# A change to a kernel

A Trainium2 kernel in raw Bass. Each change is traced through the code before it is run; then its result is given, and at the end why.

## The inputs

From the reference program:

~~~python
D_MODEL = 1024
BATCH = 1
SEQ = 2048
DEPTH = 1
DEC_BATCH = 1
DEC_SEQ = 64
PAST_LEN = 1024
CHUNK = 64
A_HEADS = 6
A_HEAD_DIM = 64
A_WIDTH = A_HEADS * A_HEAD_DIM
A_PAST_CHUNKS = 8
A_PAST_ROWS = A_PAST_CHUNKS * CHUNK
A_BAND = A_PAST_ROWS + CHUNK
A_REL_MIN = -(CHUNK - 1)
A_REL_MAX = 128
A_REL_SIZE = A_REL_MAX - A_REL_MIN + 1
ATT_SCALE = A_HEAD_DIM ** -0.5
B_HEADS = 6
B_HEAD_DIM = 64
B_WIDTH = B_HEADS * B_HEAD_DIM
B_GROUPS = 2
B_HPG = B_HEADS // B_GROUPS
B_STATE = 128
B_CONV = 4
B_CONV_DIM = B_WIDTH + 2 * B_GROUPS * B_STATE
SSD_CHUNK = 128
C_GROUPS = 4
C_GROUP_DIM = 64
C_WIDTH = C_GROUPS * C_GROUP_DIM
C_CHUNK = 128
D_MIX = A_WIDTH + B_WIDTH + C_WIDTH
IN_SIZES = (A_WIDTH, A_WIDTH, A_WIDTH, B_WIDTH, B_CONV_DIM, B_HEADS, C_WIDTH, C_WIDTH)
N_IN = 3 * A_WIDTH + B_WIDTH + B_CONV_DIM + B_HEADS + 2 * C_WIDTH
D_FF = 2816
FFN_CONV = 3
DN_ALPHA = (2 * DEPTH) ** 0.25
DN_BETA = (8 * DEPTH) ** -0.25
LN_EPS = 1e-5
RMS_EPS = 1e-5
~~~

The reference program's inputs, by name, type and shape:

~~~text
x_prompt: float32 [1, 2048, 1024]
x_sample: float32 [1, 64, 1024]
cache_attn_k: float32 [1, 1, 512, 6, 64]
cache_attn_v: float32 [1, 1, 512, 6, 64]
state_ssm: float32 [1, 1, 6, 64, 128]
state_ssm_conv: float32 [1, 1, 3, 896]
state_ffn_conv: float32 [1, 1, 2, 5632]
ln_in_g: float32 [1024]
ln_in_b: float32 [1024]
w_in: float32 [1, 1024, 2950]
attn_rel_bias: float32 [1, 6, 192]
ssm_conv_w: float32 [1, 4, 896]
ssm_conv_b: float32 [1, 896]
ssm_dt_bias: float32 [1, 6]
ssm_a_log: float32 [1, 6]
ssm_d: float32 [1, 6]
gmlp_w: float32 [1, 4, 128, 128]
gmlp_b: float32 [1, 4, 128]
mix_norm_g: float32 [1, 1024]
w_out: float32 [1, 1024, 1024]
ln1_g: float32 [1, 1024]
ln1_b: float32 [1, 1024]
ffn_w_in: float32 [1, 1024, 5632]
ffn_conv_w: float32 [1, 3, 5632]
ffn_conv_b: float32 [1, 5632]
ffn_w_out: float32 [1, 2816, 1024]
ln2_g: float32 [1, 1024]
ln2_b: float32 [1, 1024]
~~~

## The kernel

This version passes the check below. Parts that the changes do not touch are left out, as marked.

~~~python
from contextlib import ExitStack
import concourse.bass as bass
from concourse import mybir
F32 = mybir.dt.float32
F32R = mybir.dt.float32r
ALU = mybir.AluOpType
ACT = mybir.ActivationFunctionType
AX_X = mybir.AxisListType.X
P = 128
D = 1024
KD = D // P
SEQ = 2048
NSMP = 64
ROWS = SEQ + NSMP
NT = SEQ // P
# ... lines 16 to 24 left out
DFF = 2816
KF = DFF // P
# ... lines 27 to 34 left out
def wait_if(eng, sem, value):
    if not isinstance(value, int) or value > 0:
        eng.wait_ge(sem, value)
def alone(eng):
    eng.nop(nofuse=True)
def tile_rows(t):
    if isinstance(t, int):
        return slice(t * P, t * P + (NSMP if t == NT else P))
# ... lines 43 to 49 stand in the diff
        return self.ctx.enter_context(self.nc.sbuf_tensor(f"{self.stage}_{name}", shape, dt))
    def ps(self, name, shape):
        return self.ctx.enter_context(self.nc.psum_tensor(f"{self.stage}_{name}", shape, F32))
    def sem(self, name):
        return self.nc.alloc_semaphore(f"{self.stage}_{name}")
# ... lines 55 to 60 left out
def make_identity(pool, ident, zero_done, ident_done):
    pool.memset(ident[:], 0.0).then_inc(zero_done, 1)
    pool.wait_ge(zero_done, 1)
    pool.affine_select(out=ident[:], in_=ident[:], compare_op=ALU.not_equal, fill=1.0, base=0,
# ... lines 65 to 71 stand in the diff
        w_raw = m.sb("w_raw", [P, KD, NW])
        w_hi, w_lo = m.sb("w_hi", [P, KD, NW], F32R), m.sb("w_lo", [P, KD, NW], F32R)
# ... lines 74 to 84 left out
        w_hi_done, w_lo_done = m.sem("w_hi_done"), m.sem("w_lo_done")
# ... lines 86 to 95 left out
        def half(t):
            return t // 2
        def tiles(eng, step):
            step(0, 0, 0)
            step(1, 1, 0)
            with eng.Fori(1, 7) as i:
# ... lines 102 to 105 left out
        with nc.Block() as block:
            @block.sync
            def _(sp):
                sp.dma_start(x[:, 0, :], d["x_prompt"][0:P, :]).then_inc(first_x_loaded, 16)
                for k in range(KD):
# ... lines 111 to 113 left out
                    for (c, n), a in zip(cols, at):
                        sp.dma_start(w_raw[:, k, a:a + n], d["w_in"][k * P:(k + 1) * P, c:c + n]).then_inc(w_loaded[k], 16)
                def step(t, p, i):
                    n = n_rows(t)
                    sp.wait_ge(xr_done, t + 1)
                    alone(sp)
                    sp.dma_start(d["x_rows"][tile_rows(t), :], xr[:n, p, :]).then_inc(xr_stored[p], 16)
                    sp.wait_ge(hi_done, t + 1)
                    alone(sp)
                    sp.dma_start(d["xt_hi"][:, :, tile_rows(t)], xt_hi[:, p, :, :n].bitcast(F32)).then_inc(xt_stored[p], 16)
                    sp.wait_ge(lo_done, t + 1)
                    alone(sp)
                    sp.dma_start(d["xt_lo"][:, :, tile_rows(t)], xt_lo[:, p, :, :n].bitcast(F32)).then_inc(xt_stored[p], 16)
                    sp.wait_ge(vdt_done, t + 1)
                    alone(sp)
                    sp.dma_start(d["v_rows"][tile_rows(t), :], v_out[:n, p, :]).then_inc(y_stored[p], 16)
                    sp.dma_start(d["dt_rows"][tile_rows(t), :], dt_out[:n, p, :HEADS]).then_inc(y_stored[p], 16)
                    sp.wait_ge(act_out_done, t + 1)
                    alone(sp)
                    sp.dma_start(d["z_rows"][tile_rows(t), :], z_out[:n, p, :]).then_inc(y_stored[p], 16)
                    sp.dma_start(d["uv_rows"][tile_rows(t), :], uv_out[:n, p, :]).then_inc(y_stored[p], 16)
# ... lines 135 to 140 left out
            def _(pool):
# ... lines 142 to 147 left out
                pool.wait_ge(w_hi_done, 1)
                load_x(1, 1)
                def step(t, p, i):
                    if not isinstance(t, int) or t + 2 <= NT:
                        pool.wait_ge(xg_done, t + 1)
                        alone(pool)
                        load_x(t + 2, p)
                tiles(pool, step)
            @block.scalar
            def _(act):
                def weights_hi(ks):
                    for k in ks:
                        act.wait_ge(w_loaded[k], 64)
                        act.copy(w_hi[:, k, :], w_raw[:, k, :]).then_inc(w_hi_done, 1)
# ... lines 162 to 178 left out
                def step(t, p, i):
                    n = n_rows(t)
                    if not isinstance(t, int) or t + 1 <= NT:
                        hi(t + 1, 1 - p, i + p)
                    if not isinstance(t, int) or t + 2 <= NT:
                        root(t + 2)
                    act.wait_ge(y_done, t + 1)
                    if not (isinstance(t, int) and t < 2):
                        act.wait_ge(y_stored[p], 64 * i)
                    y = ps_y[:, p]
                    act.activation(z_out[:n, p, 0:128], y[:n, 0, AW:512], ACT.Silu)
                    act.activation(z_out[:n, p, 128:AW], y[:n, 1, 0:256], ACT.Silu)
                    act.activation(uv_out[:n, p, CW:], y[:n, 1, 256:512], ACT.Gelu_apprx_tanh)
                    act.activation(uv_out[:n, p, :CW], y[:n, 2, HEADS:HEADS + CW],
                                   ACT.Gelu_apprx_tanh).then_inc(act_out_done, 1)
                tiles(act, step)
            @block.vector
            def _(dve):
                def weights_lo(ks):
                    for k in ks:
                        dve.wait_ge(w_hi_done, k + 1)
                        dve.tensor_tensor(w_lo[:, k, :], w_raw[:, k, :], w_hi[:, k, :].bitcast(F32),
                                          ALU.subtract).then_inc(w_lo_done, 1)
                def norm(t, p, i):
# ... lines 203 to 211 left out
                    alone(dve)
# ... lines 213 to 239 left out
                def step(t, p, i):
                    n = n_rows(t)
                    if not isinstance(t, int) or t + 1 <= NT:
                        lo(t + 1, 1 - p)
                    if not isinstance(t, int) or t + 2 <= NT:
                        norm(t + 2, p, i + 1)
                    dve.wait_ge(y_done, t + 1)
                    dve.wait_ge(act_out_done, t + 1)
                    if not (isinstance(t, int) and t < 2):
                        dve.wait_ge(y_stored[p], 64 * i)
                    dve.tensor_copy(v_out[:n, p, :], ps_y[:n, p, 0, 0:AW])
                    dve.tensor_copy(dt_out[:n, p, :HEADS], ps_y[:n, p, 2, 0:HEADS]).then_inc(vdt_done, 1)
                tiles(dve, step)
            @block.tensor
            def _(pe):
# ... lines 255 to 263 left out
                def step(t, p, i):
                    n = n_rows(t)
                    first = isinstance(t, int) and t == 0
                    if not first and (not isinstance(t, int) or t + 1 <= NT):
                        turn(t + 1, 1 - p)
                    pe.wait_ge(lo_done, t + 1)
                    if not (isinstance(t, int) and t < 2):
                        pe.wait_ge(vdt_done, t - 1)
                    outs = [(ps_y[:n, p, b, 0:w], 512 * b, w) for b, w in enumerate((512, 512, HEADS + CW))]
                    def product(k, x):
                        out, a, w = x
                        return products(pe, out, xt_hi[:, p, k, :n], xt_lo[:, p, k, :n],
                                        w_hi[:, k, a:a + w], w_lo[:, k, a:a + w], k == 0, k == KD - 1)
                    if first:
                        for k in range(KD):
                            if k == 6:
                                turn(1, 1)
                            pe.wait_ge(w_lo_done, k + 1)
                            for x in outs:
                                last = product(k, x)
                    else:
                        for x in outs:
                            for k in range(KD):
                                last = product(k, x)
                    last.then_inc(y_done, 1)
# ... lines 289 to 295 stand in the diff
        NM = (2 * AW + XBC) // P
        NQK = 2 * AW // P
# ... lines 298 to 309 left out
        w_hi_done, w_lo_done = m.sem("w_hi_done"), m.sem("w_lo_done")
# ... lines 311 to 319 left out
        def width(g):
            return ROWS - NG * GN if isinstance(g, int) and g == NG else GN
        def gcols(g):
            if isinstance(g, int):
                return slice(g * GN, g * GN + width(g))
            return bass.ds(g * GN, GN)
        def groups(eng, step):
            step(0, 0, 0)
            step(1, 1, 0)
            with eng.Fori(1, NG // 2) as i:
                step(2 * i, 0, i)
                step(2 * i + 1, 1, i)
            step(NG, 0, NG // 2)
        def scale(j):
            return HD ** -0.5 if j < NQK // 2 else 1.0
        def tail(g):
            return isinstance(g, int) and g == NG
        def xbc_count(g, j):
            return (NXBC + 1 - j % 2) // 2 * g + j // 2
        with nc.Block() as block:
            @block.sync
            def _(sp):
                for k in range(KD):
                    if k in (1, 3):
                        ks = slice(0, KD // 2) if k == 1 else slice(KD // 2, KD)
                        for part, to in (("xt_hi", xt_hi), ("xt_lo", xt_lo)):
                            sp.dma_start(to[:, 0, ks, :].bitcast(F32), d[part][:, ks, 0:GN]).then_inc(first_xt_loaded[k // 2], 16)
                    if k >= 4:
                        sp.wait_ge(w_hi_done, k - 3)
                        sp.wait_ge(w_lo_done, k - 3)
                    rows = slice(k * P, (k + 1) * P)
                    sp.dma_start(w_raw[:, k % 4, 0:2 * AW], d["w_in"][rows, 0:2 * AW]).then_inc(w_loaded[k % 4], 16)
                    sp.dma_start(w_raw[:, k % 4, 2 * AW:], d["w_in"][rows, X0:X0 + XBC]).then_inc(w_loaded[k % 4], 16)
                def step(g, p, i):
                    n = width(g)
                    for j in range(NQK):
                        sp.wait_ge(qk_lo_done, NQK * g + j + 1)
                        alone(sp)
                        rows = slice(j * P, (j + 1) * P)
                        sp.dma_start(d["qk_hi"][rows, gcols(g)], qk_hi[:, j % 2, :n].bitcast(F32)).then_inc(qk_stored[j % 2], 16)
                        sp.dma_start(d["qk_lo"][rows, gcols(g)], qk_lo[:, j % 2, :n].bitcast(F32)).then_inc(qk_stored[j % 2], 16)
                    for j in range(NXBC):
                        sp.wait_ge(silu_done, NXBC * g + j + 1)
                        alone(sp)
                        sp.dma_start(d["xbc_t"][:, j, gcols(g)], conv_out[:, j % 2, :n]).then_inc(xbc_stored[j % 2], 16)
                groups(sp, step)
                sp.wait_ge(conv_done, NXBC * (NG + 1))
# ... lines 367 to 371 left out
                for p in range(2):
                    sp.wait_ge(qk_stored[p], 32 * (NQK // 2) * (NG + 1))
                    sp.wait_ge(xbc_stored[p], 16 * xbc_count(NG + 1, p))
            @block.gpsimd
            def _(pool):
# ... lines 377 to 388 left out
                pool.wait_ge(w_hi_done, KD - 1)
# ... lines 390 to 399 left out
                def step(g, p, i):
                    if not isinstance(g, int) or g + 2 <= NG:
                        pool.wait_ge(y_done, NM * (g + 1))
                        load_xt(g + 2, p)
# ... lines 404 to 410 left out
            def _(act):
                for k in range(KD):
                    act.wait_ge(w_loaded[k % 4], 32 * (k // 4 + 1))
                    act.copy(w_hi[:, k, :], w_raw[:, k % 4, :]).then_inc(w_hi_done, 1)
# ... lines 415 to 444 left out
            def _(dve):
                for k in range(KD):
                    dve.wait_ge(w_hi_done, k + 1)
                    dve.tensor_tensor(w_lo[:, k, :], w_raw[:, k % 4, :], w_hi[:, k, :].bitcast(F32),
                                      ALU.subtract).then_inc(w_lo_done, 1)
                dve.wait_ge(small_loaded, 128)
                dve.wait_ge(halo_zeroed, 1)
                def step(g, p, i):
                    n = width(g)
                    for j in range(NQK):
# ... lines 455 to 457 left out
                        alone(dve)
# ... lines 459 to 489 left out
            def _(pe):
                def step(g, p, i):
# ... lines 492 to 494 left out
                    def product(j, k):
                        c = slice(j * P, (j + 1) * P)
# ... lines 497 to 501 left out
                    if first:
                        for k in range(KD):
                            if k % (KD // 2) == 0:
                                pe.wait_ge(first_xt_loaded[k // (KD // 2)], 32)
                            pe.wait_ge(w_lo_done, k + 1)
# ... lines 507 to 517 left out
class Band:
# ... lines 519 to 531 left out
    def key_cols(self, c, n):
        if self.smp:
            return slice(c, c + n) if c < CACHE else slice(SEQ + c - CACHE, SEQ + c - CACHE + n)
        at = self.first() * P + c
# ... lines 536 to 542 stand in the diff
        bias, bias_up = m.sb("bias", [P, HEADS, WIN]), m.sb("bias_up", [P, HEADS, WIN])
        ident, flip, ident_r = m.sb("ident", [P, P]), m.sb("flip", [P, P]), m.sb("ident_r", [P, HD], F32R)
# ... lines 545 to 550 left out
        NFIRST, REST = 3, 512
# ... lines 552 to 567 left out
        def tiles(eng, step, before_last=None):
# ... lines 569 to 572 left out
            with eng.Fori(LOOP0 // 2, LOOP1 // 2) as i:
# ... lines 574 to 580 left out
        def heads(eng, step, before_last=None):
            def tile_step(before, cur, after, p):
                for h in range(HEADS):
                    prev = (cur, p, h - 1) if h else (before, 1 - p, HEADS - 1) if before else None
                    nxt, nxt2 = [(cur, p, x) if x < HEADS else (after, 1 - p, x - HEADS) if after else None
                                 for x in (h + 1, h + 2)]
                    step(prev, (cur, p, h), nxt, nxt2)
            tiles(eng, tile_step, before_last)
        def tile_count(b, p, each, ahead=0):
            return each * (b.t // 2 + ahead) if isinstance(b.t, int) else each // 2 * (b.t - p) + each * ahead
        with nc.Block() as block:
            @block.sync
            def _(sp):
                toeplitz = bass.AP(d["rel_ext"].tensor, 0, [[1, P], [WIN + P, HEADS], [1, WIN]])
                sp.dma_start(bias_up[:], toeplitz).then_inc(bias_loaded, 16)
                by_head = {name: d[name].rearrange("(h f) c -> f h c", f=HD) for name in ("qk_hi", "qk_lo")}
                def load(b, p):
# ... lines 598 to 600 left out
                    for part, at in (("qk_hi", 0), ("qk_lo", HD)):
                        dst = q_smp[at:at + HD, :, :] if b.smp else q[at:at + HD, p, :, :]
                        sp.dma_start(dst.bitcast(F32), by_head[part][:, 0:HEADS, cols]).then_inc(done, 16)
                    for part, k_part in (("qk_hi", k_hi), ("qk_lo", k_lo)):
                        for at in (0, HD):
                            sp.dma_start(k_part[at:at + HD, :, cols].bitcast(F32), by_head[part][:, HEADS:, cols]).then_inc(done, 16)
                    blk = slice(b.t, b.t + 1) if isinstance(b.t, int) else bass.ds(b.t, 1)
                    sp.dma_start(v[:n, blk, :], d["v_rows"][cols, :].rearrange("(a p) w -> p a w", a=1)).then_inc(done, 16)
                load(Band(0), 0)
                def step(before, cur, after, p):
                    if after is not None:
                        wait_if(sp, s_done, HEADS * cur.t)
                        alone(sp) if not isinstance(cur.t, int) else None
                        load(after, 1 - p)
# ... lines 615 to 643 left out
                def step(before, cur, after, p):
                    if before is not None:
                        store_o(before, 1 - p)
# ... lines 647 to 698 left out
                def step(prev, cur, nxt, nxt2):
                    if nxt2:
                        add_bias(nxt2)
                    take_rest(cur)
                    if prev:
                        normalise(prev)
# ... lines 705 to 737 left out
                def step(prev, cur, nxt, nxt2):
                    if nxt:
                        exp(nxt)
                    take_pt(cur)
# ... lines 742 to 747 left out
            def _(pe):
# ... lines 749 to 773 left out
                def turn(x):
# ... lines 775 to 778 left out
                    for k in range(b.nb):
                        w = b.block_rows(k)
                        at = k * P if k < NFIRST else REST + (k - NFIRST) * P
# ... lines 782 to 784 left out
                        last = pe.transpose(ps_t[:w, at:at + b.nq], s[:b.nq, h % 3, k * P:k * P + w],
                                            ident[:b.nq, :b.nq])
                    last.then_inc(turned if b.nb <= NFIRST else rest_turned, 1)
                def out(x):
# ... lines 789 to 794 left out
                    for k in range(b.nb):
                        w = b.block_rows(k)
                        blk = b.block(k)
                        blk = blk if isinstance(blk, int) else bass.ds(blk, 1)
# ... lines 799 to 805 left out
                def step(prev, cur, nxt, nxt2):
                    if nxt2:
                        score(nxt2)
                    turn(cur)
                    if prev:
                        out(prev)
# ... lines 812 to 825 left out
                for b in range(5):
                    n = P if b < 4 else NSMP
                    dst = ps_s[:n, b // 2, (b % 2) * 512:(b % 2) * 512 + AW] if b < 4 else ps_t[:n, 0:AW]
                    cols = slice(SEQ - CACHE + b * P, SEQ - CACHE + b * P + n)
                    for h in range(HEADS):
                        c = slice(h * HD, (h + 1) * HD)
                        pe.matmul(dst[:, c], k_hi[:, h, cols], ident_r[:], start=True, stop=False)
                        last = pe.matmul(dst[:, c], k_lo[:, h, cols], ident_r[:], start=False, stop=True)
# ... lines 834 to 840 stand in the diff
        e, w2, num, den = m.sb("e", [P, NC_, HEADS]), m.sb("w2", [P, NC_, HEADS]), m.sb("num", [P, NC_, HEADS]), m.sb("den", [P, NC_, HEADS])
        dta, ncum, ecum, dts, etot = (m.sb("dta", [P, NC_, HEADS]), m.sb("ncum", [P, NC_, HEADS]), m.sb("ecum", [P, NC_, HEADS]),
# ... lines 843 to 871 left out
        def chunks(eng, step):
            for t in range(4):
                step(t, t, t % 2, 0)
            with eng.Fori(1, 3) as i:
# ... lines 876 to 879 left out
        def col(t):
            return slice(t, t + 1) if isinstance(t, int) else bass.ds(t, 1)
# ... lines 882 to 885 left out
        with nc.Block() as block:
            @block.sync
            def _(sp):
# ... lines 889 to 903 left out
                def step(t, b, p, i):
                    n = n_rows(t)
                    sp.wait_ge(oc_done, t + 1)
                    alone(sp)
                    sp.dma_start(d["mixed"][tile_rows(t), 2 * AW:], oc[:n, p, :]).then_inc(o_stored[p], 16)
                    sp.wait_ge(ob_done, t + 1)
                    alone(sp)
                    sp.dma_start(d["mixed"][tile_rows(t), AW:2 * AW], ob[:n, p, :]).then_inc(o_stored[p], 16)
                    if not isinstance(t, int) or t + 4 <= NT:
                        load(t + 4, b)
# ... lines 914 to 948 left out
                def step(t, b, p, i):
                    if not isinstance(t, int) or t + 1 <= NT:
                        scale(t + 1, 1 - p)
                    back(t, b, p, i)
# ... lines 953 to 979 left out
                def step(t, b, p, i):
                    if not isinstance(t, int) or t + 1 <= NT:
                        front(t + 1, 1 - p)
# ... lines 983 to 987 left out
            def _(dve):
# ... lines 989 to 1058 left out
                def step(t, b, p, i):
                    n = n_rows(t)
                    more = not isinstance(t, int) or t + 1 <= NT
# ... lines 1062 to 1079 left out
                    for g in range(CG):
                        c = slice(g * 64, g * 64 + 64)
# ... lines 1082 to 1089 left out
            def _(pe):
# ... lines 1091 to 1121 left out
                def step(t, b, p, i):
                    n = n_rows(t)
                    more = not isinstance(t, int) or t + 1 <= NT
                    if more:
# ... lines 1126 to 1128 left out
                    for g in range(2):
                        c = slice(3 * g * HD, 3 * (g + 1) * HD)
# ... lines 1131 to 1133 left out
                    for g in range(2):
                        c = slice(3 * g * HD, 3 * (g + 1) * HD)
# ... lines 1136 to 1139 left out
                    for h in range(HEADS):
                        c = slice(h * HD, (h + 1) * HD)
                        last = pe.matmul(ps_diag[:n, c], mix[:n, p, h, :n], xdt[:n, p, c], start=True, stop=True)
                    last.then_inc(diag_done, 1)
                    if more:
# ... lines 1145 to 1159 left out
                    last.then_inc(fin_turned, 1)
                chunks(pe, step)
# ... lines 1162 to 1168 stand in the diff
        g_mix, g_ln, b_ln = m.sb("g_mix", [P, D]), m.sb("g_ln", [P, D]), m.sb("b_ln", [P, D])
        mx, x, y = m.sb("mx", [P, 2, D]), m.sb("x", [P, 2, D]), m.sb("y", [P, 2, D])
# ... lines 1171 to 1178 left out
        w_hi_done, w_lo_done, vec_loaded, g_mix_loaded = m.sem("w_hi_done"), m.sem("w_lo_done"), m.sem("vec_loaded"), m.sem("g_mix_loaded")
# ... lines 1180 to 1189 left out
        def tiles(eng, step):
            step(0, 0, 0)
            step(1, 1, 0)
            with eng.Fori(1, 7) as i:
# ... lines 1194 to 1201 left out
        with nc.Block() as block:
            @block.sync
            def _(sp):
                def load_mx(t, p):
# ... lines 1206 to 1208 left out
                    alone(sp) if not early(t) else None
                    sp.dma_start(mx[:n, p, :], d["mixed"][tile_rows(t), :]).then_inc(mx_loaded[p], 16)
                def load_x(t, p):
# ... lines 1212 to 1214 left out
                    alone(sp) if not early(t) else None
# ... lines 1216 to 1222 left out
                def step(t, p, i):
                    if exists(t, 2):
                        load_mx(t + 2, p)
                    if exists(t, 2):
                        load_x(t + 2, p)
                tiles(sp, step)
                rows = slice(SEQ, ROWS)
# ... lines 1230 to 1237 left out
            def _(pool):
# ... lines 1239 to 1242 left out
                def store_yt(t, p):
                    n = n_rows(t)
                    pool.wait_ge(y_hi_done, t + 1)
                    alone(pool)
                    pool.dma_start(d["x1t_hi"][:, :, tile_rows(t)], yt_hi[:, p, :, :n].bitcast(F32)).then_inc(yt_stored[p], 16)
                    pool.wait_ge(y_lo_done, t + 1)
                    alone(pool)
                    pool.dma_start(d["x1t_lo"][:, :, tile_rows(t)], yt_lo[:, p, :, :n].bitcast(F32)).then_inc(yt_stored[p], 16)
                def step(t, p, i):
                    n = n_rows(t)
                    if not (isinstance(t, int) and t == NT):
                        pool.wait_ge(y_done, t + 1)
                        alone(pool)
                        pool.dma_start(d["x1_rows"][tile_rows(t), :], y[:n, p, :]).then_inc(y_stored[p], 16)
                    if not (isinstance(t, int) and t == 0):
                        store_yt(t - 1, 1 - p)
# ... lines 1259 to 1263 left out
            def _(act):
# ... lines 1265 to 1284 left out
                def weights_hi(ks):
                    for k in ks:
                        act.wait_ge(w_loaded[k], 16)
                        act.copy(w_hi[:, k, :], w_raw[:, k, :]).then_inc(w_hi_done, 1)
# ... lines 1289 to 1294 left out
                def step(t, p, i):
                    n = n_rows(t)
                    if exists(t, 1):
                        hi_m(t + 1, 1 - p)
                    if exists(t, 2):
                        squares(t + 2, p, i + 1)
                    act.wait_ge(var_done, t + 1)
                    act.activation(sd[:n, 1:2], sd[:n, 0:1], ACT.Sqrt).then_inc(sd_done, 1)
                    if not (isinstance(t, int) and t == 0):
                        hi_y(t - 1, 1 - p, i - 1 + p)
# ... lines 1305 to 1307 left out
            def _(dve):
# ... lines 1309 to 1332 left out
                def weights_lo(ks):
                    for k in ks:
                        dve.wait_ge(w_hi_done, k + 1)
                        dve.tensor_tensor(w_lo[:, k, :], w_raw[:, k, :], w_hi[:, k, :].bitcast(F32),
                                          ALU.subtract).then_inc(w_lo_done, 1)
# ... lines 1338 to 1343 left out
                def step(t, p, i):
# ... lines 1345 to 1361 left out
                    alone(dve)
# ... lines 1363 to 1380 left out
            def _(pe):
# ... lines 1382 to 1397 left out
                def step(t, p, i):
# ... lines 1399 to 1408 left out
                    if first:
                        for k in range(KD):
                            if k == 6:
                                turn_m(1, 1)
                            pe.wait_ge(w_lo_done, k + 1)
# ... lines 1414 to 1422 left out
                tiles(pe, step)
# ... lines 1424 to 1430 stand in the diff
        REST = SEQ - (NG - 1) * GW
        LASTW = REST + NSMP
        U = 2 * NG
        MT = 2 * KF
# ... lines 1435 to 1439 left out
        conv = m.sb("conv", [P, 2, GW])
        gate, h = m.sb("gate", [P, NG, GW]), m.sb("h", [P, 2, GW])
# ... lines 1442 to 1446 left out
        xt_loaded = [m.sem(f"xt_loaded{g}") for g in range(NG)]
        second_xt_loaded = m.sem("second_xt_loaded")
        w_loaded = [m.sem("w_loaded0"), m.sem("w_loaded1")]
        w_hi_done, w_lo_done = m.sem("w_hi_done"), m.sem("w_lo_done")
        mm_done, smp_done, tap0_done, smp_in_done, tap1_done, conv_done, gate_done, h_done = (
            m.sem("mm_done"), m.sem("smp_done"), m.sem("tap0_done"), m.sem("smp_in_done"), m.sem("tap1_done"), m.sem("conv_done"),
            m.sem("gate_done"), m.sem("h_done"))
# ... lines 1454 to 1462 stand in the diff
            return 2 * g + half if isinstance(j, int) and j == 0 else NG * half + g
        def split_next(j, v):
            if isinstance(j, int) and j == 0:
                return {U - 2: 0, U - 1: 1}.get(v)
            return {NG: 0, U - 1: 1}.get(v)
        def one(a, m_):
            return a[:, m_:m_ + 1] if isinstance(m_, int) else a[:, bass.ds(m_, 1)]
        def gwidth(g):
            return LASTW if g == NG - 1 else GW
        def stored_before(j, g):
            return ((NG + 1) // 2 if g % 2 == 0 else NG // 2) * j + g // 2
        with nc.Block() as block:
# ... lines 1475 to 1481 stand in the diff
                    for part, to in (("x1t_hi", xt_hi), ("x1t_lo", xt_lo)):
                        sp.dma_start(to[:, ks, H:H + GW].bitcast(F32), d[part][:, ks, 0:GW]).then_inc(done, 16)
                def load_xt(g):
                    c = slice(g * GW, g * GW + gwidth(g))
                    to = slice(H + g * GW, H + g * GW + gwidth(g))
# ... lines 1487 to 1493 left out
                load_w(0, 0)
                load_first_xt(slice(0, KD // 2), xt_loaded[0])
                load_first_xt(slice(KD // 2, KD), second_xt_loaded)
# ... lines 1497 to 1515 stand in the diff
                sp.wait_ge(states_stored, 32)
            @block.gpsimd
            def _(pool):
# ... lines 1519 to 1525 stand in the diff
                        pool.wait_ge(conv_done, U * j + v + 1)
                        pool.wait_ge(gate_done, NG * j + g + 1)
# ... lines 1528 to 1541 stand in the diff
                    act.wait_ge(w_loaded[half], 16 * (j + 1))
                    if isinstance(j, int) and j == 1:
                        act.wait_ge(mm_done, place(0, half, NG - 1) + 1)
                    else:
                        wait_if(act, mm_done, U * (j - 1) + NG * (half + 1))
                    act.copy(w_hi[:, half], w_raw[:, half]).then_inc(w_hi_done, 1)
                split_hi(0, 0)
                act.wait_ge(vec_turned, 1)
# ... lines 1550 to 1556 stand in the diff
                        mt = j + half * KF
                        n = REST if g == NG - 1 else GW
                        act.wait_ge(mm_done, u + 1)
                        if isinstance(j, int) and j == 0:
                            wait_if(act, (gate_done, h_done)[half], g)
                        else:
                            if v < 2:
                                act.wait_ge(h_done, NG * j)
                            if v >= NG + 2:
                                act.wait_ge(h_done, NG * j + v - NG - 1)
                            if 2 <= v < NG + 2:
                                act.wait_ge(gate_done, NG * j + v - 1)
                        if g == NG - 1:
                            act.copy(smp[:, half, H:], ps_y[:, v % 8, H + REST:H + LASTW])
                            last2 = ps_y[:, v % 8, REST:REST + 2 * NSMP].rearrange("p (a b) -> p a b", b=NSMP)[:, :, 0:2]
                            act.copy(one_state(mt), last2).then_inc(smp_done, 1)
                        alone(act)
                        act.activation(conv[:, v % 2, :n], ps_y[:, v % 8, 0:n], ACT.Identity,
                                       bias=one(vecs[:, 3, :], mt), scale=one(vecs[:, 0, :], mt)).then_inc(tap0_done, 1)
                        if half == 0:
# ... lines 1577 to 1597 stand in the diff
            @block.vector
            def _(dve):
                def split_lo(j, half):
                    dve.wait_ge(w_hi_done, 2 * j + half + 1)
                    dve.tensor_tensor(w_lo[:, half], w_raw[:, half], w_hi[:, half].bitcast(F32), ALU.subtract).then_inc(w_lo_done, 1)
# ... lines 1603 to 1605 left out
                def step(j, more):
                    for v in range(U):
                        half, g = group(j, v)
                        u = U * j + v
                        mt = j + half * KF
                        n = REST if g == NG - 1 else GW
# ... lines 1612 to 1614 left out
                        if g == NG - 1:
                            dve.wait_ge(smp_done, 2 * j + half + 1)
                            s = smp[:, half]
                            m_ = slice(mt, mt + 1) if isinstance(mt, int) else bass.ds(mt, 1)
                            dve.tensor_copy(s[:, 0:H], vecs[:, 4:6, m_].rearrange("p a b -> p (a b)")).then_inc(smp_in_done, 1)
                            dve.wait_ge(smp_in_done, 4 * (2 * j + half) + 1)
                            cs = c[:, REST:LASTW]
                            dve.tensor_scalar(cs, s[:, 0:NSMP], w0, b, ALU.mult, ALU.add).then_inc(smp_in_done, 1)
                            dve.wait_ge(smp_in_done, 4 * (2 * j + half) + 2)
                            dve.scalar_tensor_tensor(out=cs, in0=s[:, 1:1 + NSMP], scalar=w1, in1=cs, op0=ALU.mult,
                                                     op1=ALU.add).then_inc(smp_in_done, 1)
                            dve.wait_ge(smp_in_done, 4 * (2 * j + half) + 3)
# ... lines 1627 to 1630 left out
                        dve.wait_ge(tap1_done, u + 1)
                        dve.scalar_tensor_tensor(out=c[:, :n], in0=y[:, 2:2 + n], scalar=w2, in1=c[:, :n], op0=ALU.mult,
# ... lines 1633 to 1642 stand in the diff
                pe.wait_ge(vec_loaded, 64)
                for e in range(3):
                    last = pe.transpose(ps_y[:, 0, 2 * MT * e:2 * MT * (e + 1)], vec_rows[:, e, :], ident[0:2 * MT, 0:2 * MT])
# ... lines 1646 to 1652 stand in the diff
                            pe.wait_ge(xt_loaded[g], 32)
                        if g == 0:
                            pe.wait_ge(w_lo_done, 2 * j + half + 1)
                        wait_if(pe, conv_done, U * j + v - 1)
                        n = H + gwidth(g)
                        for k in range(KD):
                            if isinstance(j, int) and j == 0 and v == 0 and k == KD // 2:
                                pe.wait_ge(second_xt_loaded, 32)
                            last = products(pe, ps_y[:, v % 8, :n], w_hi[:, half, k, :], w_lo[:, half, k, :],
                                            xt_hi[:, k, g * GW:g * GW + n], xt_lo[:, k, g * GW:g * GW + n],
                                            k == 0, k == KD - 1)
                        last.then_inc(mm_done, 1)
                pairs(pe, step)
                pe.wait_ge(conv_done, U * KF)
                for e in range(2):
                    last = pe.transpose(ps_y[0:2 * MT, 0, e * P:(e + 1) * P],
                                        states[:, 2 * e:2 * e + 2, :].rearrange("p a b -> p (a b)"), ident[:])
# ... lines 1670 to 1676 stand in the diff
        w_hi, w_lo = m.sb("w_hi", [P, KF, D], F32R), m.sb("w_lo", [P, KF, D], F32R)
        h_raw = m.sb("h_raw", [P, RING, PK, P])
# ... lines 1679 to 1685 left out
        w_hi_done, w_lo_done, vec_loaded = m.sem("w_hi_done"), m.sem("w_lo_done"), m.sem("vec_loaded")
# ... lines 1687 to 1693 left out
        def tiles(eng, step):
            step(2, 0, 1)
            step(3, 1, 1)
            with eng.Fori(2, NT // 2) as i:
# ... lines 1698 to 1702 left out
        class Piece:
# ... lines 1704 to 1718 left out
        with nc.Block() as block:
            @block.sync
            def _(sp):
                def load_w(k):
                    if k >= NRAW:
                        sp.wait_ge(w_hi_done, k - NRAW + 1)
                        sp.wait_ge(w_lo_done, k - NRAW + 1)
                    sp.dma_start(raw[:, k % NRAW, :], d["ffn_w_out"][k * P:(k + 1) * P, :]).then_inc(w_loaded[k % NRAW], 16)
                def load_piece(t, c):
                    x = Piece(t, c)
                    wait_if(sp, h_lo_done, x.number - 2)
                    alone(sp) if not isinstance(t, int) else None
                    sp.dma_start(h_raw[:, x.slot, :, :x.n], d["h_t"][:, PK * c:PK * (c + 1), tile_rows(t)]).then_inc(h_loaded[x.slot], 16)
                def load_x(t, p):
                    sp.dma_start(y[:n_rows(t), p, :], d["x1_rows"][tile_rows(t), :]).then_inc(x_loaded[p], 16)
                for k in range(2):
                    load_w(k)
                for c in range(NPC):
                    load_piece(0, c)
                    load_piece(1, c)
                    for k in range(PK * (c + 1), min(PK * (c + 2), KF)):
                        load_w(k)
                sp.wait_ge(w_lo_done, KF)
# ... lines 1742 to 1745 left out
                def step(t, p, i):
                    for c in range(NPC):
                        load_piece(t, c)
                        if c == 8:
                            sp.wait_ge(y_stored[p], 16 * i)
                            alone(sp)
                            load_x(t, p)
                tiles(sp, step)
            @block.gpsimd
            def _(pool):
                def store(t, p):
                    n = n_rows(t)
                    pool.wait_ge(y_done, t + 1)
                    alone(pool)
# ... lines 1760 to 1764 left out
                def step(t, p, i):
                    store(t - 1, 1 - p)
# ... lines 1767 to 1771 left out
            def _(act):
# ... lines 1773 to 1776 left out
                for ks, pieces in first_pieces():
                    for k in ks:
                        act.wait_ge(w_loaded[k % NRAW], 16 * (k // NRAW + 1))
                        act.copy(w_hi[:, k, :], raw[:, k % NRAW, :]).then_inc(w_hi_done, 1)
                    for x in pieces:
                        hi(x)
                def step(t, p, i):
                    for c in range(NPC):
                        hi(Piece(t, c))
                        if c == 1 and is_tile(t, 2):
                            root(0)
                        if c == 4:
                            root(t - 1)
# ... lines 1790 to 1796 left out
            def _(dve):
# ... lines 1798 to 1828 left out
                for ks, pieces in first_pieces():
                    for k in ks:
                        dve.wait_ge(w_hi_done, k + 1)
                        dve.tensor_tensor(w_lo[:, k, :], raw[:, k % NRAW, :], w_hi[:, k, :].bitcast(F32),
                                          ALU.subtract).then_inc(w_lo_done, 1)
                    for x in pieces:
                        lo(x)
                def step(t, p, i):
                    for c in range(NPC):
                        lo(Piece(t, c))
                        if is_tile(t, 2) and c == 0:
                            norm(0, 0, 0)
                        if is_tile(t, 2) and c == 1:
                            finish(0, 0)
                        if c == 2:
                            norm(t - 1, 1 - p, i - 1 + p)
                        if c == 5:
                            finish(t - 1, 1 - p)
# ... lines 1847 to 1850 left out
            def _(pe):
# ... lines 1852 to 1859 left out
                for ks, pieces in first_pieces():
                    pe.wait_ge(w_lo_done, ks[-1] + 1)
                    for t, x in enumerate(pieces):
                        multiply(x, 2 + t)
                def step(t, p, i):
                    if not (isinstance(t, int) and t < 4):
                        pe.wait_ge(sum_done, t - 1)
                    for c in range(NPC):
                        multiply(Piece(t, c), p)
# ... lines 1869 to 1911 left out
~~~

## The check

Each version is built for the chip and then run in the instruction-level simulator with its race detector on. The run must end, and the outputs must be finite and agree with the reference within bounds. A version can fail by a data race, a semaphore race, a deadlock, NaN or inf, wrong values, a read of memory that it has not written, or a refusal by the build. The simulator fills memory that was never written with NaN and refuses most reads of bytes that still belong to an earlier tile. The race detector takes semaphore waits and drains, with what follows from them, as order. Queue order serves between TensorE's matmuls and transposes, except in the row-tile case below; on another engine it does not order a compute instruction's write after an earlier compute instruction's read, whatever the distance. It also counts as data races, when nothing orders them, two engines on one PSUM bank and 32-partition quadrant, reads included; two matmuls from different row tiles of one tiling mode into one bank and quadrant; and two Pool instructions in which different Q7 cores both read or both write the same 16 partitions, the cores being counted from each operand's start partition. A wait on an engine's compute instruction covers its earlier compute instructions. Most reads of SBUF or PSUM bytes last written under another tensor's name are refused, padding included.

## Change 1, to the kernel above

~~~diff
--- before.py
+++ after.py
@@ -43,7 +43,7 @@
     return bass.ds(t * P, P)
 def n_rows(t):
     return NSMP if isinstance(t, int) and t == NT else P
-class Stage:
+class Place:
     def __init__(self, nc, ctx, stage):
         self.nc, self.ctx, self.stage = nc, ctx, stage
     def sb(self, name, shape, dt=F32):
@@ -65,7 +65,7 @@
                        pattern=[[-1, P]], channel_multiplier=1).then_inc(ident_done, 1)
 def project_rows(nc, d):
     with nc.cleanup_on_exit(), ExitStack() as ctx:
-        m = Stage(nc, ctx, "pr")
+        m = Place(nc, ctx, "pr")
         cols = [(V0, 512), (V0 + 512, 256), (G0, CW), (DT0, HEADS + CW)]
         at = [0, 512, 768, 1024]
         NW = 1024 + HEADS + CW
@@ -289,7 +289,7 @@
                 tiles(pe, step)
 def project_features(nc, d):
     with nc.cleanup_on_exit(), ExitStack() as ctx:
-        m = Stage(nc, ctx, "pf")
+        m = Place(nc, ctx, "pf")
         GN = 304
         NG = ROWS // GN
         TAIL = SEQ - NG * GN
@@ -536,7 +536,7 @@
         return slice(at, at + n) if isinstance(at, int) else bass.ds(at, n)
 def attention(nc, d):
     with nc.cleanup_on_exit(), ExitStack() as ctx:
-        m = Stage(nc, ctx, "at")
+        m = Place(nc, ctx, "at")
         k_hi, k_lo, v = m.sb("k_hi", [P, HEADS, ROWS], F32R), m.sb("k_lo", [P, HEADS, ROWS], F32R), m.sb("v", [P, NT + 1, AW])
         q, q_smp = m.sb("q", [P, 2, HEADS, P], F32R), m.sb("q_smp", [P, HEADS, NSMP], F32R)
         cache = m.sb("cache", [P, 4, HEADS, 2, HD])
@@ -834,7 +834,7 @@
                     last.then_inc(rows_turned, 1)
 def ssd_and_gmlp(nc, d):
     with nc.cleanup_on_exit(), ExitStack() as ctx:
-        m = Stage(nc, ctx, "sg")
+        m = Place(nc, ctx, "sg")
         NC_ = NT + 1
         ident, upper, ones = m.sb("ident", [P, P]), m.sb("upper", [P, P]), m.sb("ones", [P, P])
         dt = m.sb("dt", [P, NC_, HEADS])
@@ -1162,7 +1162,7 @@
                 turn_state(NT + 3)
 def mix_out(nc, d):
     with nc.cleanup_on_exit(), ExitStack() as ctx:
-        m = Stage(nc, ctx, "mo")
+        m = Place(nc, ctx, "mo")
         segs = [(0, AW), (AW, AW), (2 * AW, CW)]
         w_raw = m.sb("w_raw", [P, KD, D])
         w_hi, w_lo = m.sb("w_hi", [P, KD, D], F32R), m.sb("w_lo", [P, KD, D], F32R)
@@ -1424,7 +1424,7 @@
                 turn_y(NT, 0)
 def ffn_up(nc, d):
     with nc.cleanup_on_exit(), ExitStack() as ctx:
-        m = Stage(nc, ctx, "fu")
+        m = Place(nc, ctx, "fu")
         H = 2
         GW = 424
         NG = -(-ROWS // GW)
@@ -1454,9 +1454,10 @@
         h_stored = [m.sem("h_stored0"), m.sem("h_stored1")]
         states_turned, states_done, states_stored = m.sem("states_turned"), m.sem("states_done"), m.sem("states_stored")
         def pairs(eng, step):
-            step(0)
-            with eng.Fori(1, KF) as j:
-                step(j)
+            step(0, True)
+            with eng.Fori(1, KF - 1) as j:
+                step(j, True)
+            step(KF - 1, False)
         def group(j, v):
             return (v % 2, v // 2) if isinstance(j, int) and j == 0 else (v // NG, v % NG)
         def place(j, half, g):
@@ -1475,7 +1476,7 @@
             @block.sync
             def _(sp):
                 def load_w(j, half):
-                    c = (j * P if isinstance(j, int) else j * P) + half * DFF
+                    c = j * P + half * DFF
                     cols = slice(c, c + P) if isinstance(c, int) else bass.ds(c, P)
                     sp.dma_start(w_raw[:, half], d["ffn_w_in"][:, cols].rearrange("(k p) c -> p k c", p=P)).then_inc(w_loaded[half], 16)
                 def load_first_xt(ks, done):
@@ -1497,19 +1498,21 @@
                 load_w(0, 1)
                 for g in range(1, NG):
                     load_xt(g)
-                def step(j):
-                    if isinstance(j, int):
-                        for half in range(2):
-                            sp.wait_ge(w_hi_done, half + 1)
-                            sp.wait_ge(w_lo_done, half + 1)
-                            load_w(j + 1, half)
-                step(0)
-                with sp.Fori(1, KF - 1) as j:
-                    for half in range(2):
+                def step(j, more):
+                    for half in range(2 if more else 0):
                         sp.wait_ge(w_hi_done, 2 * j + half + 1)
                         sp.wait_ge(w_lo_done, 2 * j + half + 1)
                         alone(sp)
                         load_w(j + 1, half)
+                    for g in range(NG):
+                        sp.wait_ge(h_done, NG * j + g + 1)
+                        alone(sp)
+                        k = slice(j, j + 1) if isinstance(j, int) else bass.ds(j, 1)
+                        sp.dma_start(d["h_t"][:, k, g * GW:g * GW + gwidth(g)].rearrange("p a c -> p (a c)"),
+                                     h[:, g % 2, :gwidth(g)]).then_inc(h_stored[g % 2], 16)
+                pairs(sp, step)
+                sp.wait_ge(h_stored[0], 16 * stored_before(KF, 0))
+                sp.wait_ge(h_stored[1], 16 * stored_before(KF, 1))
                 sp.wait_ge(states_done, 2)
                 sp.dma_start(d["prompt_ffn_conv"].rearrange("c (m p) -> (c m) p", p=P), states_t[:, 0, :]).then_inc(states_stored, 16)
                 sp.dma_start(d["sample_ffn_conv"].rearrange("c (m p) -> (c m) p", p=P), states_t[:, 1, :]).then_inc(states_stored, 16)
@@ -1519,7 +1522,7 @@
                 pool.memset(xt_hi[:, :, 0:H].bitcast(F32), 0.0)
                 pool.memset(xt_lo[:, :, 0:H].bitcast(F32), 0.0).then_inc(edge_done, 1)
                 make_identity(pool, ident, zero_done, ident_done)
-                def step(j):
+                def step(j, more):
                     for g in range(NG):
                         n = gwidth(g)
                         v = place(j, 1, g)
@@ -1528,14 +1531,7 @@
                         if not (isinstance(j, int) and g < 2):
                             pool.wait_ge(h_stored[g % 2], 16 * stored_before(j, g))
                         pool.tensor_tensor(h[:, g % 2, :n], conv[:, v % 2, :n], gate[:, g, :n], ALU.mult).then_inc(h_done, 1)
-                        pool.wait_ge(h_done, NG * j + g + 1)
-                        alone(pool)
-                        k = slice(j, j + 1) if isinstance(j, int) else bass.ds(j, 1)
-                        pool.dma_start(d["h_t"][:, k, g * GW:g * GW + n].rearrange("p a c -> p (a c)"),
-                                       h[:, g % 2, :n]).then_inc(h_stored[g % 2], 16)
                 pairs(pool, step)
-                pool.wait_ge(h_stored[0], 16 * stored_before(KF, 0))
-                pool.wait_ge(h_stored[1], 16 * stored_before(KF, 1))
             @block.scalar
             def _(act):
                 def split_hi(j, half):
@@ -1550,7 +1546,7 @@
                 act.copy(vecs[:].rearrange("p a b -> p (a b)"), ps_y[:, 0, 0:6 * MT]).then_inc(vec_done, 1)
                 act.wait_ge(vec_done, 1)
                 split_hi(0, 1)
-                def step(j):
+                def step(j, more):
                     for v in range(U):
                         half, g = group(j, v)
                         u = U * j + v
@@ -1577,21 +1573,12 @@
                             act.wait_ge(conv_done, u + 1)
                             wait_if(act, h_done, NG * (j - 1) + g + 1)
                             act.activation(gate[:, g, :gwidth(g)], conv[:, v % 2, :gwidth(g)], ACT.Silu).then_inc(gate_done, 1)
-                        if split_next(j, v) is not None:
-                            nxt(j, split_next(j, v))
+                        if more and split_next(j, v) is not None:
+                            split_hi(j + 1, split_next(j, v))
                 def one_state(mt):
                     a = states[:, :, mt:mt + 1] if isinstance(mt, int) else states[:, :, bass.ds(mt, 1)]
                     return a.rearrange("p (x y) b -> p x (y b)", x=2)
-                def nxt(j, half):
-                    if peel[0]:
-                        return
-                    split_hi(j + 1, half)
-                peel = [False]
-                step(0)
-                with act.Fori(1, KF - 1) as j:
-                    step(j)
-                peel[0] = True
-                step(KF - 1)
+                pairs(act, step)
                 act.wait_ge(states_turned, 1)
                 act.copy(states_t[:, 0, :], ps_y[0:2 * MT, 0, 0:P]).then_inc(states_done, 1)
                 act.copy(states_t[:, 1, :], ps_y[0:2 * MT, 0, P:2 * P]).then_inc(states_done, 1)
@@ -1633,10 +1620,7 @@
                                                  op1=ALU.add).then_inc(conv_done, 1)
                         if more and split_next(j, v) is not None:
                             split_lo(j + 1, split_next(j, v))
-                step(0, True)
-                with dve.Fori(1, KF - 1) as j:
-                    step(j, True)
-                step(KF - 1, False)
+                pairs(dve, step)
             @block.tensor
             def _(pe):
                 pe.wait_ge(ident_done, 1)
@@ -1646,7 +1630,7 @@
                 last.then_inc(vec_turned, 1)
                 pe.wait_ge(vec_done, 1)
                 pe.wait_ge(edge_done, 1)
-                def step(j):
+                def step(j, more):
                     for v in range(U):
                         half, g = group(j, v)
                         if isinstance(j, int) and j == 0 and half == 0:
@@ -1670,7 +1654,7 @@
                 last.then_inc(states_turned, 1)
 def ffn_down(nc, d):
     with nc.cleanup_on_exit(), ExitStack() as ctx:
-        m = Stage(nc, ctx, "fd")
+        m = Place(nc, ctx, "fd")
         PK = 2
         NPC = KF // PK
         RING = 4
~~~

### Trace

1. The diff, hunk by hunk.
- `class Stage` becomes `class Place`, and seven printed constructors (pr, pf, at, sg, mo, fu, fd) follow. Buffers and semaphores keep their names.
- `pairs` in `ffn_up` becomes `step(0, True)`, `Fori(1, KF - 1)` with True, then `step(KF - 1, False)`. The last trip now has a Python int for `j`.
- `load_w` loses a conditional whose two arms were equal.
- The sync `step` gains `more` and the five `h_t` stores from `h[:, g % 2]`, incrementing `h_stored`. It also takes over the two final `h_stored` waits.
- The Pool `step` gains `more` and loses its wait on `h_done`, its DMA and the final waits.
- Act drops `nxt` and `peel` in favour of `more` and `pairs`. Vector uses `pairs`. PE gains `more`.

2. Rename. The parameters and the `sb`, `ps` and `sem` methods are unchanged, and the name prefixes come from the stage string. All seven printed constructors are altered. Nothing here touches the order of execution.

3. Numbers. ROWS = 2112 and GW = 424, so NG = 5 and U = 10; DFF = 2816 gives KF = 22. The `h` slots are `g % 2`: g = 0, 2, 4 use slot 0 and g = 1, 3 use slot 1. `stored_before(j, g)` is 3j + g//2 for even g and 2j + g//2 for odd g.

4. Weight loads on sync. Trip 0 waits for `w_hi_done` and `w_lo_done` at 1 and 2, then loads weights 1. Trip j in 1..20 waits for 2j+1 and 2j+2, then loads weights j+1; trip 20 loads weights 21. Trip 21 has `range(0)`. That is 22 loads per half, and `act.wait_ge(w_loaded[half], 16 * (j + 1))` at j = 21 asks for 352 = 16·22. The counts agree.

5. Can the stores, now ahead of the next weight loads on sync, close a cycle? At trip j sync loads weights j+1 before it waits on any `h_done` of trip j. Act's `split_hi(j + 1, 0)`, at v = 5 of trip j (v = 8 for j = 0), needs that load, which needs only the splits of weights j. For j ≥ 1 those splits are in trip j-1. The last product of trip j-1 needs conv v = 9 of j-1, which needs no weights beyond j-1. Sync therefore leaves trip j-1 and issues load j+1. On the other side, Pool at (j, g) needs the store of the slot's previous product, which sync issues right after that product's `h_done`. The printed lines show no cycle.

6. Data into the store. Sync waits `sp.wait_ge(h_done, NG * j + g + 1)`. At j = 0, g = 0 that is 1, the first product; at j = 21, g = 4 it is 110, the last. The read follows the write across engines. `gwidth(4)` is LASTW = SEQ - 4·424 + 64 = 416 on both sides. The source is SBUF and the destination DRAM with no cast, which a sync DMA may do. The removed Pool wait on `h_done` served only the DMA that left.

7. Act, Vector and PE under the new `pairs`. Act and Vector already ran trip 21 as an int, with `more` replacing `peel`. On PE the printed int tests ask for `j == 0`, and `wait_if(pe, conv_done, U * j + v - 1)` gives 209 at j = 21, v = 0, a correct number. `group` and `place` take their special form only for j = 0. These engines see the same waits as before.

8. Pool at the peeled trip: does any test there treat every int as the first trip? The line is `if not (isinstance(j, int) and g < 2): pool.wait_ge(h_stored[g % 2], 16 * stored_before(j, g))`. At j = 0 no wait is needed for g = 0 and 1, since both slots are fresh. Trips 1..20 are register values and wait: at j = 20, g = 0 for 16·60. At j = 21 the value is an int, so g = 0 and g = 1 skip the wait. The skipped values are 16·63 for slot 0 and 16·42 for slot 1.

9. What those skipped waits guarded. The store of (20, 4) reads `h[:, 0]`, and the store of (20, 3) reads `h[:, 1]`. The last Pool waits in trip 20 are `h_stored[0]` at g = 4, 16·62, covering stores through (20, 2), and `h_stored[1]` at g = 3, 16·41, covering (20, 1). Neither covers the reads in question.

10. Does another chain order them? Before (21, 0) Pool waits only for `conv_done` at 10·21 + 5 + 1 = 216 and `gate_done` at 106. Conv and gate depend on matmuls, taps and `h_done`, which Pool itself raises before the store. In the printed lines only Pool and the end of sync's block wait on `h_stored`. Sync does not wait for its own stores within a trip, and trip 21 issues no weight load. Before the change these DMAs sat on Pool's own queue and trip 21 was a register trip that waited. The Trainium skill says the ordering available for a DMA is its completion semaphore, so issue on sync orders nothing for Pool's write.

11. The result: `pool.tensor_tensor(h[:, 0, :424], ...)` at (21, 0) writes bytes that the DMA of (20, 4) reads, columns 0..415, and (21, 1) does the same against (20, 3). In practice the DMA likely ends well before, so the values may well be right, but no semaphore says so.

12. Counts after that: Pool at (21, 2) waits 16·64, all the slot 0 stores issued by then, so full completion is needed. The final waits are 16·66 and 16·44, the totals. No wait can pass on a partial sum.

13. Weighing. Build, deadlock and counting checks close on the printed lines. The unordered read and write on `h` at the last trip exists on every schedule, because the detector goes by waits and not by elapsed time. The forecast is a data race between Pool's product at j = 21, g = 0 and sync's store of j = 20, g = 4.

Verdict before the run: it fails with a data race (chance of passing: 4 in 100).

### Result

The version failed with a data race.

~~~text
RaceCondition: Single-core race (core 0)
WRITE(fu_h) without proper synchronization with prior op READ(fu_h) that updates fu_h_stored0 to 1008, but this WRITE only waited on fu_h_stored0 >= 992 since its last clear or decrement (169 increments before that are not counted). The prior op is SDMA packets on HWDGE queue of SP (qSPDynamicHW) engines 0,1,2,3,4,5,6,7,8,9,10,11,12,13,14,15 (#738 on engine 0).
Prior Instruction I-11358 :  SP DMACopy out=[dt.float32@h_t_set:R[SP_tmp_11356][[46464, 128], [1, 416]], R64[SP_bcreg1_lo:SP_bcreg1_hi]] in=[dt.float32@fu_h_set:[[848, 128], [1, 416]], R64[SP_bcreg1_lo:SP_bcreg1_hi]] queue=qSPDynamicHW mode=Copy oob_is_err=True cce_op=AluOpType.bypass single_packet=False ant_dge_precooked=True  update:S[fu_h_stored0]+=16
Current Instruction I-11482 :  PL TensorTensor wait:S[fu_gate_done]>=106 out=[dt.float32@fu_h_set:[[848, 128], [1, 424]]] in=[dt.float32@fu_conv_set+424:[[848, 128], [1, 424]], dt.float32@fu_gate_set:[[2120, 128], [1, 424]]] op=AluOpType.mult  update:S[fu_h_done]++1
~~~

## Trying a fix

Steps 8 and 9 found it: trip 21 is now an int, so the Pool guard skips `h_stored[0]` at g = 0. The message's 1008 is 16·63, the store of (20, 4), 416 columns; its 992 is 16·62, Pool's last wait. The write is (21, 0), with `fu_gate_done` 106. The skipped 16·42 at g = 1 is the same slip.

~~~diff
--- before.py
+++ after.py
@@ -1529,5 +1529,5 @@
                         pool.wait_ge(conv_done, U * j + v + 1)
                         pool.wait_ge(gate_done, NG * j + g + 1)
-                        if not (isinstance(j, int) and g < 2):
+                        if not (isinstance(j, int) and j == 0 and g < 2):
                             pool.wait_ge(h_stored[g % 2], 16 * stored_before(j, g))
                         pool.tensor_tensor(h[:, g % 2, :n], conv[:, v % 2, :n], gate[:, g, :n], ALU.mult).then_inc(h_done, 1)
~~~

With `j == 0` in the test, Pool waits for 1008 before (21, 0) and 672 before (21, 1), which are exactly the increments of all earlier stores on each slot. Sync issues those stores in trip 20 after products already counted, so no cycle arises. Only the two fresh slots at j = 0 stay unguarded. The other printed int tests name j == 0 or j == 1. The remaining risk is a second fault in left-out lines that the first one hid. Chance of passing: 92 in 100.

The patched version passed the check.

The patch cures the fault: the run passed, though the patched version was not run on a chip. It restores the skipped waits and gives up only the unordered overlap of the first two products of trip 21 with the last stores from their slots; the change stays whole. "The other printed int tests name j == 0 or j == 1" is false: tests such as `k = slice(j, j + 1) if isinstance(j, int) else bass.ds(j, 1)` name neither, and only choose a slice form. No other place needs mending.

## Why change 1 failed

The rule comes from the Trainium skill, and the message shows it missed: a DMA's full completion count shows that it has finished; here that is 1008, and Pool had only waited for 992. Before the change, `Fori(1, KF)` ran the last trip with a register `j`, so the guard's int test was false there and the wait was emitted.

A chip has no order here either. Several groups of matmuls lie between store and write, so damage is possible but likely rare; not run.

The trace in hindsight. The forecast was right, by the true cause. Steps 8 to 10 decided it: the int test, the skipped count, and no other chain of waits.

Step 5 is false in "which needs no weights beyond j-1": in trips from 1 on, Act runs `split_hi(j + 1, 0)` at v = 5, and in trip 0 at v = 8, in either case before its tap for v = 9. So conv v = 9 of trip j-1 needs half 0 of weights j. The conclusion survives, since sync issues that load before its `h_done` waits of the same trip.

The pass of the patched version settles the doubts about a cycle and the counts. The second pair, (21, 1) against the store of (20, 3), is not named by the message; the patched version restores its wait too.

To carry over. When a loop's last trip is peeled so that its index becomes a Python int, check every `isinstance(j, int)` test in the bodies that now run it: one meant for the first trip may drop waits on buffers still being read.
